# Input-range statistics rebuilt as grouped row and column energies for both operands, with a new K order, delayed output stores and an earlier prologue

A Trainium2 kernel in Tile, reviewed for correctness before it was run.

## The reference

~~~python
import numpy as np
def setup_inputs():
    m, k, n = 4096, 4096, 4096
    return {
        "a": np.random.randn(m, k).astype(np.float32),
        "b": np.random.randn(k, n).astype(np.float32),
    }
def reference(a: np.ndarray, b: np.ndarray) -> np.ndarray:
    x = np.matmul(a, b)
    return 0.5 * x * (1 + np.tanh(np.sqrt(2 / np.pi) * (x + 0.044715 * x**3)))
import ml_dtypes as _ml_dtypes
import numpy as _np
_setup_inputs, _reference = setup_inputs, reference
def setup_inputs():
    def given(v):
        return v.astype(_np.float32) if getattr(v, "dtype", None) == _np.float64 else v
    return {name: given(v) for name, v in _setup_inputs().items()}
def reference(**inputs):
    out = _reference(**inputs)
    one = not isinstance(out, (tuple, list))
    got = [_np.asarray(v).astype(t) for v, t in zip([out] if one else out, ['float32'])]
    return got[0] if one else tuple(got)
import numpy as _np_drawn
_drawn = setup_inputs
def setup_inputs():
    _np_drawn.random.seed(234168313)
    return _drawn()
~~~

## The kernel before

This version passed the check below.

~~~python
from contextlib import ExitStack
import concourse.bass as bass
import concourse.tile as tile
from concourse import mybir
from concourse._compat import with_exitstack
F32 = mybir.dt.float32
F16 = mybir.dt.float16
BF16 = mybir.dt.bfloat16
U32 = mybir.dt.uint32
I32 = mybir.dt.int32
ACT = mybir.ActivationFunctionType
ALU = mybir.AluOpType
AX = mybir.AxisListType
P = 128
Q = 32
NC = 512
KC = 1024
NJ = KC // P
RUN = KC // 4
RT = 4
TM = RT * P
AHEAD = 2
PRODUCTS = [
    ("Y", "11", ("12", "22", 1)),
    ("X", ("11", "12", -1), "22"),
    ("X", ("12", "22", -1), ("21", "22", 1)),
    ("X", ("11", "22", -1), ("11", "22", -1)),
    ("X", "22", ("21", "11", 1)),
    ("Y", ("22", "21", -1), "11"),
    ("Y", ("21", "11", -1), ("11", "12", 1)),
]
NP = len(PRODUCTS)
QPH = 4
SQUARE_MAX = 2.0**26
A_LOW, A_RATIO = 2.0**-8, 16.0
B_LOW, B_RATIO = 2.0**-13, 64.0
TOTAL_MAX = 2.0**60
def general_path(tc, a, b, out):
    nc = tc.nc
    M, K = a.shape
    _, N = b.shape
    NCHK = K // KC
    a_v = a.rearrange("(x mm) (c g r) -> c g mm x r", mm=Q, g=4, r=RUN)
    b_v = b.rearrange("(c p j) n -> c p j n", p=P, j=NJ)
    with ExitStack() as ctx:
        pool = ctx.enter_context(tc.tile_pool(name="gen", bufs=2))
        psum_pool = ctx.enter_context(tc.tile_pool(name="gps", bufs=2, space=bass.MemoryType.PSUM))
        with tc.For_i(0, N, NC) as n0:
            bc = pool.tile([P, NCHK, NJ, NC], BF16, name="gB", tag="gB")
            for c in range(NCHK):
                nc.gpsimd.dma_start(out=bc[:, c, :, :], in_=b_v[c, :, :, bass.ds(n0, NC)])
            for t in range(M // P):
                at = pool.tile([P, NCHK, NJ, P], BF16, name="gA", tag="gA")
                for c in range(NCHK):
                    s = pool.tile([P, 4, RUN], BF16, name="gS", tag="gS")
                    for g in range(4):
                        nc.gpsimd.dma_start(
                            out=s[g * Q : (g + 1) * Q, :, :], in_=a_v[c, g, :, 4 * t : 4 * t + 4, :]
                        )
                    nc.vector.transpose(
                        at[:, c, :, :].rearrange("p j (mb q) -> p j mb q", q=Q),
                        s.rearrange("p mb (q j) -> p j mb q", j=NJ),
                    )
                acc = psum_pool.tile([P, NC], F32, name="gacc", tag="gacc")
                for c in range(NCHK):
                    for j in range(NJ):
                        nc.tensor.matmul(
                            acc[:, :], at[:, c, j, :], bc[:, c, j, :],
                            start=(c == 0 and j == 0), stop=(c == NCHK - 1 and j == NJ - 1),
                        )
                y = pool.tile([P, NC], F32, name="gy", tag="gy")
                nc.scalar.activation(y[:, :], acc[:, :], ACT.Gelu_apprx_tanh)
                nc.sync.dma_start(out=out[t * P : (t + 1) * P, bass.ds(n0, NC)], in_=y[:, :])
@with_exitstack
def half_path(
    ctx: ExitStack,
    tc: tile.TileContext,
    a: bass.AP,
    b: bass.AP,
    out: bass.AP,
):
    nc = tc.nc
    M, K = a.shape
    _, N = b.shape
    MH, KH, NH = M // 2, K // 2, N // 2
    NMB = MH // TM
    NNB = NH // NC
    CH = KH // KC
    pool = ctx.enter_context(tc.tile_pool(name="sb", bufs=1))
    psum_pool = ctx.enter_context(tc.tile_pool(name="psum", bufs=1, space=bass.MemoryType.PSUM))
    dram_pool = ctx.enter_context(tc.tile_pool(name="dram", bufs=1, space=bass.MemoryType.DRAM))
    n_seg = M * K // (P * RUN)
    stat_a = pool.tile([P, n_seg], F32, name="stat_a", tag="stat_a")
    stat_b = pool.tile([P, 3, 2 * NNB], F32, name="stat_b", tag="stat_b")
    segments = iter(range(n_seg))
    checks = iter(range(2 * NNB))
    a_v = a.rearrange("(x mm) (c g r) -> c g mm x r", mm=Q, g=4, r=RUN)
    b_v = b.rearrange("(c p j) n -> c p j n", p=P, j=NJ)
    a_tiles, b_tiles = {}, {}
    a_slot = {"11": 0, "12": 1, "22": 2, "21": 3}
    b_slot = {"12": 0, "22": 1, "21": 2, "11": 3}
    staged = {}
    def load_a(mb, quad, c):
        ih, kh = int(quad[0]) - 1, int(quad[1]) - 1
        x0 = (ih * MH + mb * TM) // Q
        s = pool.tile([P, TM // Q, RUN], F16, name="stage", tag="stage", bufs=2)
        for g in range(4):
            nc.gpsimd.dma_start(
                out=s[g * Q : (g + 1) * Q, :, :],
                in_=a_v[kh * CH + c, g, :, x0 : x0 + TM // Q, :],
            )
        staged[mb, quad, c] = s
    def turn_a(mb, quad, c):
        s = staged.pop((mb, quad, c))
        t = pool.tile([P, NJ // 2, TM * 2], F16, name="aT", tag=f"aT{a_slot[quad]}{c}")
        src = s.bitcast(U32).rearrange("p mb (q jj) -> p jj mb q", q=Q)
        dst = t.bitcast(U32).rearrange("p jj (mb q) -> p jj mb q", q=Q)
        nc.vector.transpose(dst, src)
        a_tiles[mb, quad, c] = t
        for x in range(TM // Q):
            k = next(segments)
            junk = pool.tile([P, RUN], BF16, name="junk", tag="junk")
            nc.scalar.activation(
                junk[:, :], s[:, x, :], ACT.Square, accum_out=stat_a[:, k : k + 1]
            )
    def load_b(nb, quad, c):
        kh, jh = int(quad[0]) - 1, int(quad[1]) - 1
        n0 = jh * NH + nb * NC
        t = pool.tile([P, NJ, NC], F16, name="bR", tag=f"bR{b_slot[quad]}{c}")
        nc.gpsimd.dma_start(out=t[:, :, :], in_=b_v[kh * CH + c, :, :, n0 : n0 + NC])
        b_tiles[nb, quad, c] = t
    def part(tiles, blk, quad, q):
        t = tiles[blk, quad, q // 2].rearrange("p x y -> p (x y)")
        w = 4 * NC
        return t[:, (q % 2) * w : (q % 2 + 1) * w]
    energy, squares = {}, {}
    W = 2 * NC
    def square_b(nb, quad, c, h):
        src = b_tiles[nb, quad, c].rearrange("p x y -> p (x y)")[:, h * W : (h + 1) * W]
        half = quad[1]
        if half not in energy:
            t = energy[half] = pool.tile([P, W], BF16, name="energy", tag=f"energy{half}")
        else:
            t = pool.tile([P, W], BF16, name="square", tag="square", bufs=2)
            squares.setdefault(half, []).append(t)
        nc.scalar.activation(t[:, :], src, ACT.Square)
    def add_squares():
        for half in squares:
            for t in squares[half]:
                tt(energy[half], energy[half], t, ALU.add)
        squares.clear()
    def weigh_b():
        for half in sorted(energy):
            k, t = next(checks), energy[half]
            nc.vector.tensor_tensor(out=t[:, :NC], in0=t[:, :NC], in1=t[:, NC:], op=ALU.add)
            for r, op in enumerate((ALU.max, ALU.min, ALU.add)):
                nc.vector.tensor_reduce(
                    out=stat_b[:, r, k : k + 1], in_=t[:, :NC], axis=AX.X, op=op
                )
        energy.clear()
    def gather():
        s = pool.tile([P, 6], F32, name="seen", tag="seen")
        for r, op in enumerate((ALU.max, ALU.min, ALU.add)):
            nc.vector.tensor_reduce(out=s[:, r : r + 1], in_=stat_a[:, :], axis=AX.X, op=op)
            nc.vector.tensor_reduce(out=s[:, 3 + r : 4 + r], in_=stat_b[:, r, :], axis=AX.X, op=op)
        d = dram_pool.tile([P, 6], F32, name="seen_d", tag="seen_d")
        nc.sync.dma_start(out=d[:, :], in_=s[:, :])
        return d
    def verdict(d):
        row = {}
        for f in (0, 3):
            row[f] = pool.tile([P, W], BF16, name="row", tag=f"energy{1 + f // 3}").bitcast(F32)
            row[f] = row[f][0:1, : 3 * P].rearrange("o (p f) -> o p f", f=3)
            nc.sync.dma_start(
                out=row[f], in_=d.rearrange("(o p) f -> o p f", o=1)[:, :, f : f + 3]
            )
        v = pool.tile([1, 6], F32, name="v", tag="v")
        for r, op in enumerate((ALU.max, ALU.min, ALU.add)):
            for f in (r, 3 + r):
                nc.vector.tensor_reduce(
                    out=v[:, f : f + 1], in_=row[f - r][:, :, r], axis=AX.X, op=op
                )
        ok = pool.tile([1, 9], F32, name="ok", tag="ok")
        k = 0
        for f, low, ratio in ((0, A_LOW, A_RATIO), (3, B_LOW, B_RATIO)):
            for src, bound, op in (
                (f, SQUARE_MAX, ALU.is_le), (f + 1, low, ALU.is_ge), (f + 2, TOTAL_MAX, ALU.is_le)
            ):
                nc.vector.tensor_scalar(
                    out=ok[:, k : k + 1], in0=v[:, src : src + 1], scalar1=bound, scalar2=None, op0=op
                )
                k += 1
            nc.vector.tensor_scalar(
                out=v[:, f + 1 : f + 2], in0=v[:, f + 1 : f + 2], scalar1=ratio, scalar2=None, op0=ALU.mult
            )
            nc.vector.tensor_tensor(
                out=ok[:, k : k + 1], in0=v[:, f : f + 1], in1=v[:, f + 1 : f + 2], op=ALU.is_le
            )
            k += 1
        nc.vector.tensor_reduce(out=ok[:, 8:9], in_=ok[:, 0:8], axis=AX.X, op=ALU.min)
        flag = pool.tile([1, 1], I32, name="flag", tag="flag")
        nc.vector.tensor_copy(out=flag[:, :], in_=ok[:, 8:9])
        return flag
    sums = {}
    def make_sums(mb, nb, s, q):
        _, oa, ob = PRODUCTS[s]
        got = []
        for tiles, blk, o, tag in ((a_tiles, mb, oa, "aS"), (b_tiles, nb, ob, "bS")):
            if isinstance(o, str):
                got.append(part(tiles, blk, o, q))
                continue
            t = pool.tile([P, 4 * NC], F16, name=tag, tag=tag, bufs=AHEAD + 1)
            nc.vector.tensor_tensor(
                out=t[:, :], in0=part(tiles, blk, o[0], q), in1=part(tiles, blk, o[1], q),
                op=ALU.add if o[2] > 0 else ALU.subtract,
            )
            got.append(t)
        sums[mb, nb, s, q] = got
    groups = []
    order = list(range(NNB))
    for mb in range(NMB):
        groups += [(mb, nb) for nb in order]
        order = order[-1:] + order[:-1]
    banks = {}
    post = {}
    def multiply(gi, s, q):
        mb, nb = groups[gi]
        chain = PRODUCTS[s][0]
        first = q == 0 and (s == 0 or s == 1)
        sa, sb = sums.pop((mb, nb, s, q))
        sa = sa.rearrange("p (jj m e) -> p jj m e", jj=2, e=2)
        sb = sb.rearrange("p (kt n) -> p kt n", n=NC)
        for i in range(RT):
            if first:
                par = (gi + (chain == "Y")) % 2
                banks[chain, i] = psum_pool.tile([P, NC], F32, name=f"acc{chain}", tag=f"bank{par}{i}")
            for j in range(4):
                nc.tensor.matmul(
                    banks[chain, i][:, :],
                    sa[:, j // 2, i * P : (i + 1) * P, j % 2],
                    sb[:, j, :],
                    start=first and j == 0,
                    stop=q == QPH - 1 and j == 3,
                    skip_group_check=True,
                )
            if q == QPH - 1:
                settle(gi, s, i)
    def keep(tag, src, bufs):
        t = pool.tile([P, NC], F32, name=tag, tag=tag, bufs=bufs)
        nc.scalar.copy(out=t[:, :], in_=src[:, :])
        return t
    def emit(gi, i, ih, jh, y, src):
        mb, nb = groups[gi]
        nc.scalar.activation(y[:, :], src[:, :], ACT.Gelu_apprx_tanh)
        r0 = ih * MH + mb * TM + i * P
        c0 = jh * NH + nb * NC
        nc.sync.dma_start(out=out[r0 : r0 + P, c0 : c0 + NC], in_=y[:, :])
    def new_y():
        return pool.tile([P, NC], F32, name="y", tag="y", bufs=4)
    def tt(o, x, y, op):
        nc.vector.tensor_tensor(out=o[:, :], in0=x[:, :], in1=y[:, :], op=op)
    def settle(gi, s, i):
        X, Y = banks.get(("X", i)), banks.get(("Y", i))
        if s == 1:
            m5 = keep("m5", X, 2)
            y = new_y()
            tt(y, Y, m5, ALU.subtract)
            emit(gi, i, 0, 1, y, y)
        elif s == 2:
            post["x7", i] = keep("x7", X, RT)
        elif s == 3:
            x1 = post["x1", i] = keep("x1", X, RT)
            x7 = post["x7", i]
            tt(x7, x1, x7, ALU.subtract)
            tt(x1, Y, x1, ALU.subtract)
        elif s == 4:
            y = new_y()
            emit(gi, i, 0, 0, y, X)
            x1 = post["x1", i]
            tt(x1, X, x1, ALU.add)
        elif s == 5:
            y = new_y()
            tt(y, post.pop(("x1", i)), Y, ALU.subtract)
            emit(gi, i, 1, 0, y, y)
        elif s == 6:
            y = new_y()
            tt(y, Y, post.pop(("x7", i)), ALU.add)
            emit(gi, i, 1, 1, y, y)
    before = {}
    def at(gi, s, q, fn, *args):
        before.setdefault((gi * NP + s) * QPH + q, []).append((fn, args))
    def load_and_turn(gi, quad, c):
        load_a(0, quad, c)
        turn_a(0, quad, c)
    first = -AHEAD * QPH
    T0 = -3
    for c in range(CH):
        at(0, 0, T0 + 2 * c, load_a, 0, "11", c)
        at(0, 0, T0 + 2 * c, load_b, 0, "12", c)
        at(0, 0, T0 + 2 * c, load_b, 0, "22", c)
        at(0, 0, T0 + 2 * c, turn_a, 0, "11", c)
    for c in range(CH):
        at(0, 0, c, load_a, 0, "12", c)
        at(0, 0, 1 + 2 * c, turn_a, 0, "12", c)
    for c in range(CH):
        at(0, 0, 2 + c, load_a, 0, "22", c)
        at(0, 0, 2 + c, load_b, 0, "21", c)
        at(0, 1, 1 + 2 * c, turn_a, 0, "22", c)
    for c in range(CH):
        at(0, 1, c, load_b, 0, "11", c)
    for c in range(CH):
        at(0, 1, 2 + c, load_a, 0, "21", c)
        at(0, 2, 1 + 2 * c, turn_a, 0, "21", c)
    nxt_b = {"12": "22", "22": "21", "21": "12", "11": "11"}
    nxt_a = {"11": "12", "12": "22", "22": "11", "21": "21"}
    def move_slots(slots, nxt):
        old = dict(slots)
        for quad in slots:
            slots[quad] = old[nxt[quad]]
    for gi in range(len(groups) - 1):
        (mb, nb), (mb1, nb1) = groups[gi], groups[gi + 1]
        na, nbb = mb1 != mb, nb1 != nb
        if na:
            at(gi, 3, 0, move_slots, a_slot, nxt_a)
        if nbb:
            at(gi, 3, 0, move_slots, b_slot, nxt_b)
        for c in range(CH):
            if nbb:
                at(gi, 3, 2 * c + 1, load_b, nb1, "12", c)
                at(gi, 4, 2 * c + 1, load_b, nb1, "22", c)
                at(gi, 6, 2 * c + 1, load_b, nb1, "21", c)
            if na:
                at(gi, 4, c, load_a, mb1, "11", c)
                at(gi, 5, 2 * c, turn_a, mb1, "11", c)
                at(gi, 5, 2 * c + 1, load_a, mb1, "12", c)
                at(gi, 6, 2 * c, turn_a, mb1, "12", c)
                at(gi, 6, 2 * c + 1, load_a, mb1, "22", c)
                at(gi + 1, 0, 2 * c + 1, turn_a, mb1, "22", c)
                at(gi + 1, 1, c, load_a, mb1, "21", c)
                at(gi + 1, 3 + c, 0, turn_a, mb1, "21", c)
            if nbb:
                at(gi, 6, 2 * c + 1, load_b, nb1, "11", c)
    for mb in range(NMB):
        gi = mb * NNB + 1
        nb = groups[gi][1]
        pieces = [(quad, c, h) for quad in ("22", "12", "21", "11") for c in range(CH) for h in range(NJ // 2)]
        for x, piece in enumerate(pieces):
            n = x // 2 if x < 16 else x - 8
            at(gi, n // QPH, n % QPH, square_b, nb, *piece)
            at(gi, (n + 1) // QPH, (n + 1) % QPH, add_squares)
        at(gi, 6, 2, weigh_b)
    said = {}
    def ask():
        said["seen"] = gather()
    def answer():
        said["flag"] = verdict(said["seen"])
    def read():
        said["value"] = nc.values_load(
            said["flag"][0:1, 0:1], min_val=0, max_val=1,
            skip_runtime_bounds_check_because="a comparison's result",
        )
    at(len(groups) - 2, 0, 0, ask)
    at(len(groups) - 2, 3, 0, answer)
    at(len(groups) - 1, 0, 0, read)
    with tc.manual_schedule():
        steps = [(gi, s, q) for gi in range(len(groups)) for s in range(NP) for q in range(QPH)]
        for n in range(T0, len(steps)):
            for fn, args in before.get(n, ()):
                fn(*args)
            if 0 <= n + AHEAD < len(steps):
                gi, s, q = steps[n + AHEAD]
                make_sums(*groups[gi], s, q)
            if n >= 0:
                multiply(*steps[n])
    return said["value"]
def kernel_body(tc: tile.TileContext, a: bass.AP, b: bass.AP, out: bass.AP):
    stands = half_path(tc, a, b, out)
    with tc.If(stands == 0):
        general_path(tc, a, b, out)
_INS = ['a', 'b']
_OUTS = [((4096, 4096), 'float32')]
def kernel(**inputs):
    import numpy as _np
    import concourse.bacc as _bacc
    import concourse.tile as _tile
    from concourse import mybir as _mybir
    from concourse.bass_utils import run_bass_kernel_spmd as _run
    nc = _bacc.Bacc("TRN2", target_bir_lowering=False, num_devices=1)
    arrays, args = {}, []
    for name in _INS:
        a = _np.ascontiguousarray(inputs[name])
        if a.dtype.kind in "iu":
            a = a.astype(_np.int64)
        arrays[f"in_{name}_dram"] = a
        args.append(nc.dram_tensor(f"in_{name}_dram", a.shape, _mybir.dt.from_np(a.dtype), kind="ExternalInput").ap())
    for i, (shape, dtype) in enumerate(_OUTS):
        dt = _mybir.dt.from_np(_np.dtype(dtype))
        args.append(nc.dram_tensor(f"out_{i}_dram", shape, dt, kind="ExternalOutput").ap())
    with _tile.TileContext(nc) as tc:
        kernel_body(tc, *args)
    r = _run(nc, [arrays], core_ids=[0])
    got = tuple(r.results[0][f"out_{i}_dram"] for i in range(len(_OUTS)))
    return got[0]
~~~

## The change

The guard that decides whether the fp16 Strassen-Winograd result stands now measures both operands alike. It takes energies per row of `a` and per column of `b`, squared from the resident tiles by ScalarE, folded in bf16, block-transposed and summed over 32 partitions, so one bound and one ratio serve both. K is reordered inside each partition group's contiguous run of 256 K values, and `load_b` follows with eight DMAs. Output activations are queued in `waiting` and issued a little later, so ScalarE does not wait on a fresh VectorE result, and the first loads are issued earlier.

~~~diff
--- before.py
+++ after.py
@@ -31,10 +31,10 @@
 ]
 NP = len(PRODUCTS)
 QPH = 4
 SQUARE_MAX = 2.0**26
-A_LOW, A_RATIO = 2.0**-8, 16.0
-B_LOW, B_RATIO = 2.0**-13, 64.0
+SQUARE_MIN = 2.0**-6
+RATIO = 4.0
 TOTAL_MAX = 2.0**60
 def general_path(tc, a, b, out):
     nc = tc.nc
     M, K = a.shape
@@ -88,15 +88,16 @@
     CH = KH // KC
     pool = ctx.enter_context(tc.tile_pool(name="sb", bufs=1))
     psum_pool = ctx.enter_context(tc.tile_pool(name="psum", bufs=1, space=bass.MemoryType.PSUM))
     dram_pool = ctx.enter_context(tc.tile_pool(name="dram", bufs=1, space=bass.MemoryType.DRAM))
-    n_seg = M * K // (P * RUN)
-    stat_a = pool.tile([P, n_seg], F32, name="stat_a", tag="stat_a")
-    stat_b = pool.tile([P, 3, 2 * NNB], F32, name="stat_b", tag="stat_b")
-    segments = iter(range(n_seg))
-    checks = iter(range(2 * NNB))
+    NX = TM // Q
+    stats = {
+        which: pool.tile([P, 2 * n * NX], F32, name=f"stat_{which}", tag=f"stat_{which}")
+        for which, n in (("a", NMB), ("b", NNB))
+    }
+    checks = {which: iter(range(stats[which].shape[1] // NX)) for which in stats}
     a_v = a.rearrange("(x mm) (c g r) -> c g mm x r", mm=Q, g=4, r=RUN)
-    b_v = b.rearrange("(c p j) n -> c p j n", p=P, j=NJ)
+    b_v = b.rearrange("(c g jj q e) n -> c g e q jj n", g=4, q=Q, e=2, jj=NJ // 2)
     a_tiles, b_tiles = {}, {}
     a_slot = {"11": 0, "12": 1, "22": 2, "21": 3}
     b_slot = {"12": 0, "22": 1, "21": 2, "11": 3}
     staged = {}
@@ -112,58 +113,60 @@
         staged[mb, quad, c] = s
     def turn_a(mb, quad, c):
         s = staged.pop((mb, quad, c))
         t = pool.tile([P, NJ // 2, TM * 2], F16, name="aT", tag=f"aT{a_slot[quad]}{c}")
-        src = s.bitcast(U32).rearrange("p mb (q jj) -> p jj mb q", q=Q)
+        src = s.bitcast(U32).rearrange("p mb (jj q) -> p jj mb q", q=Q)
         dst = t.bitcast(U32).rearrange("p jj (mb q) -> p jj mb q", q=Q)
         nc.vector.transpose(dst, src)
         a_tiles[mb, quad, c] = t
-        for x in range(TM // Q):
-            k = next(segments)
-            junk = pool.tile([P, RUN], BF16, name="junk", tag="junk")
-            nc.scalar.activation(
-                junk[:, :], s[:, x, :], ACT.Square, accum_out=stat_a[:, k : k + 1]
-            )
     def load_b(nb, quad, c):
         kh, jh = int(quad[0]) - 1, int(quad[1]) - 1
         n0 = jh * NH + nb * NC
         t = pool.tile([P, NJ, NC], F16, name="bR", tag=f"bR{b_slot[quad]}{c}")
-        nc.gpsimd.dma_start(out=t[:, :, :], in_=b_v[kh * CH + c, :, :, n0 : n0 + NC])
+        for g in range(4):
+            for e in range(2):
+                nc.gpsimd.dma_start(
+                    out=t[g * Q : (g + 1) * Q, e::2, :],
+                    in_=b_v[kh * CH + c, g, e, :, :, n0 : n0 + NC],
+                )
         b_tiles[nb, quad, c] = t
     def part(tiles, blk, quad, q):
         t = tiles[blk, quad, q // 2].rearrange("p x y -> p (x y)")
         w = 4 * NC
         return t[:, (q % 2) * w : (q % 2 + 1) * w]
-    energy, squares = {}, {}
+    energy, squares = {}, []
     W = 2 * NC
-    def square_b(nb, quad, c, h):
-        src = b_tiles[nb, quad, c].rearrange("p x y -> p (x y)")[:, h * W : (h + 1) * W]
-        half = quad[1]
+    def square(which, blk, quad, c, h):
+        src = (a_tiles if which == "a" else b_tiles)[blk, quad, c]
+        src = src.rearrange("p x y -> p (x y)")[:, h * W : (h + 1) * W]
+        half = quad[which == "b"]
         if half not in energy:
             t = energy[half] = pool.tile([P, W], BF16, name="energy", tag=f"energy{half}")
         else:
             t = pool.tile([P, W], BF16, name="square", tag="square", bufs=2)
-            squares.setdefault(half, []).append(t)
+            squares.append((half, t))
         nc.scalar.activation(t[:, :], src, ACT.Square)
     def add_squares():
-        for half in squares:
-            for t in squares[half]:
-                tt(energy[half], energy[half], t, ALU.add)
+        for half, t in squares:
+            tt(energy[half], energy[half], t, ALU.add)
         squares.clear()
-    def weigh_b():
+    def weigh(which):
         for half in sorted(energy):
-            k, t = next(checks), energy[half]
-            nc.vector.tensor_tensor(out=t[:, :NC], in0=t[:, :NC], in1=t[:, NC:], op=ALU.add)
-            for r, op in enumerate((ALU.max, ALU.min, ALU.add)):
-                nc.vector.tensor_reduce(
-                    out=stat_b[:, r, k : k + 1], in_=t[:, :NC], axis=AX.X, op=op
-                )
+            k, t = next(checks[which]), energy[half]
+            pair = t.rearrange("p (m e) -> p e m", e=2) if which == "a" else t.rearrange("p (e m) -> p e m", e=2)
+            u = pool.tile([P, W], BF16, name="square", tag="square", bufs=2)
+            nc.vector.tensor_tensor(out=u[:, :NC], in0=pair[:, 0, :], in1=pair[:, 1, :], op=ALU.add)
+            nc.vector.transpose(u[:, NC:], u[:, :NC])
+            nc.vector.tensor_reduce(
+                out=stats[which][:, k * NX : (k + 1) * NX],
+                in_=u[:, NC:].rearrange("p (x q) -> p x q", q=Q), axis=AX.X, op=ALU.add,
+            )
         energy.clear()
     def gather():
         s = pool.tile([P, 6], F32, name="seen", tag="seen")
         for r, op in enumerate((ALU.max, ALU.min, ALU.add)):
-            nc.vector.tensor_reduce(out=s[:, r : r + 1], in_=stat_a[:, :], axis=AX.X, op=op)
-            nc.vector.tensor_reduce(out=s[:, 3 + r : 4 + r], in_=stat_b[:, r, :], axis=AX.X, op=op)
+            for f, which in ((r, "a"), (3 + r, "b")):
+                nc.vector.tensor_reduce(out=s[:, f : f + 1], in_=stats[which][:, :], axis=AX.X, op=op)
         d = dram_pool.tile([P, 6], F32, name="seen_d", tag="seen_d")
         nc.sync.dma_start(out=d[:, :], in_=s[:, :])
         return d
     def verdict(d):
@@ -181,18 +184,18 @@
                     out=v[:, f : f + 1], in_=row[f - r][:, :, r], axis=AX.X, op=op
                 )
         ok = pool.tile([1, 9], F32, name="ok", tag="ok")
         k = 0
-        for f, low, ratio in ((0, A_LOW, A_RATIO), (3, B_LOW, B_RATIO)):
+        for f in (0, 3):
             for src, bound, op in (
-                (f, SQUARE_MAX, ALU.is_le), (f + 1, low, ALU.is_ge), (f + 2, TOTAL_MAX, ALU.is_le)
+                (f, SQUARE_MAX, ALU.is_le), (f + 1, SQUARE_MIN, ALU.is_ge), (f + 2, TOTAL_MAX, ALU.is_le)
             ):
                 nc.vector.tensor_scalar(
                     out=ok[:, k : k + 1], in0=v[:, src : src + 1], scalar1=bound, scalar2=None, op0=op
                 )
                 k += 1
             nc.vector.tensor_scalar(
-                out=v[:, f + 1 : f + 2], in0=v[:, f + 1 : f + 2], scalar1=ratio, scalar2=None, op0=ALU.mult
+                out=v[:, f + 1 : f + 2], in0=v[:, f + 1 : f + 2], scalar1=RATIO, scalar2=None, op0=ALU.mult
             )
             nc.vector.tensor_tensor(
                 out=ok[:, k : k + 1], in0=v[:, f : f + 1], in1=v[:, f + 1 : f + 2], op=ALU.is_le
             )
@@ -248,8 +251,13 @@
     def keep(tag, src, bufs):
         t = pool.tile([P, NC], F32, name=tag, tag=tag, bufs=bufs)
         nc.scalar.copy(out=t[:, :], in_=src[:, :])
         return t
+    waiting = []
+    def flush():
+        for args in waiting:
+            emit(*args)
+        waiting.clear()
     def emit(gi, i, ih, jh, y, src):
         mb, nb = groups[gi]
         nc.scalar.activation(y[:, :], src[:, :], ACT.Gelu_apprx_tanh)
         r0 = ih * MH + mb * TM + i * P
@@ -262,11 +270,12 @@
     def settle(gi, s, i):
         X, Y = banks.get(("X", i)), banks.get(("Y", i))
         if s == 1:
             m5 = keep("m5", X, 2)
+            flush()
             y = new_y()
             tt(y, Y, m5, ALU.subtract)
-            emit(gi, i, 0, 1, y, y)
+            waiting.append((gi, i, 0, 1, y, y))
         elif s == 2:
             post["x7", i] = keep("x7", X, RT)
         elif s == 3:
             x1 = post["x1", i] = keep("x1", X, RT)
@@ -280,38 +289,39 @@
             tt(x1, X, x1, ALU.add)
         elif s == 5:
             y = new_y()
             tt(y, post.pop(("x1", i)), Y, ALU.subtract)
-            emit(gi, i, 1, 0, y, y)
+            flush()
+            waiting.append((gi, i, 1, 0, y, y))
         elif s == 6:
             y = new_y()
             tt(y, Y, post.pop(("x7", i)), ALU.add)
-            emit(gi, i, 1, 1, y, y)
+            flush()
+            waiting.append((gi, i, 1, 1, y, y))
     before = {}
     def at(gi, s, q, fn, *args):
         before.setdefault((gi * NP + s) * QPH + q, []).append((fn, args))
     def load_and_turn(gi, quad, c):
         load_a(0, quad, c)
         turn_a(0, quad, c)
-    first = -AHEAD * QPH
     T0 = -3
     for c in range(CH):
-        at(0, 0, T0 + 2 * c, load_a, 0, "11", c)
-        at(0, 0, T0 + 2 * c, load_b, 0, "12", c)
-        at(0, 0, T0 + 2 * c, load_b, 0, "22", c)
-        at(0, 0, T0 + 2 * c, turn_a, 0, "11", c)
+        at(0, 0, T0, load_a, 0, "11", c)
+        at(0, 0, T0, load_b, 0, "12", c)
+        at(0, 0, T0, load_b, 0, "22", c)
+        at(0, 0, T0 + 3 * c, turn_a, 0, "11", c)
     for c in range(CH):
-        at(0, 0, c, load_a, 0, "12", c)
-        at(0, 0, 1 + 2 * c, turn_a, 0, "12", c)
+        at(0, 0, 0, load_a, 0, "12", c)
+        at(0, 0, 2 + 2 * c, turn_a, 0, "12", c)
     for c in range(CH):
-        at(0, 0, 2 + c, load_a, 0, "22", c)
-        at(0, 0, 2 + c, load_b, 0, "21", c)
-        at(0, 1, 1 + 2 * c, turn_a, 0, "22", c)
+        at(0, 0, 3, load_a, 0, "22", c)
+        at(0, 0, 3, load_b, 0, "21", c)
+        at(0, 1, 2 + 2 * c, turn_a, 0, "22", c)
     for c in range(CH):
-        at(0, 1, c, load_b, 0, "11", c)
+        at(0, 1, 0, load_b, 0, "11", c)
     for c in range(CH):
-        at(0, 1, 2 + c, load_a, 0, "21", c)
-        at(0, 2, 1 + 2 * c, turn_a, 0, "21", c)
+        at(0, 1, 3, load_a, 0, "21", c)
+        at(0, 2, 2 + 2 * c, turn_a, 0, "21", c)
     nxt_b = {"12": "22", "22": "21", "21": "12", "11": "11"}
     nxt_a = {"11": "12", "12": "22", "22": "11", "21": "21"}
     def move_slots(slots, nxt):
         old = dict(slots)
@@ -340,16 +350,20 @@
                 at(gi + 1, 3 + c, 0, turn_a, mb1, "21", c)
             if nbb:
                 at(gi, 6, 2 * c + 1, load_b, nb1, "11", c)
     for mb in range(NMB):
-        gi = mb * NNB + 1
-        nb = groups[gi][1]
-        pieces = [(quad, c, h) for quad in ("22", "12", "21", "11") for c in range(CH) for h in range(NJ // 2)]
-        for x, piece in enumerate(pieces):
-            n = x // 2 if x < 16 else x - 8
-            at(gi, n // QPH, n % QPH, square_b, nb, *piece)
-            at(gi, (n + 1) // QPH, (n + 1) % QPH, add_squares)
-        at(gi, 6, 2, weigh_b)
+        for which, gi in (("b", mb * NNB + 1), ("a", mb * NNB + 2)):
+            blk = groups[gi][which == "b"]
+            pieces = [
+                (quad, c, h) for quad in ("22", "12", "21", "11")
+                for c in range(CH) for h in range(NJ // 2)
+            ]
+            n_two = len(pieces) - NP * QPH + 2
+            for x, piece in enumerate(pieces):
+                n = max(x // 2, x - n_two)
+                at(gi, n // QPH, n % QPH, square, which, blk, *piece)
+                at(gi, (n + 1) // QPH, (n + 1) % QPH, add_squares)
+            at(gi, 6, 2, weigh, which)
     said = {}
     def ask():
         said["seen"] = gather()
     def answer():
@@ -369,10 +383,12 @@
                 fn(*args)
             if 0 <= n + AHEAD < len(steps):
                 gi, s, q = steps[n + AHEAD]
                 make_sums(*groups[gi], s, q)
+            flush()
             if n >= 0:
                 multiply(*steps[n])
+        flush()
     return said["value"]
 def kernel_body(tc: tile.TileContext, a: bass.AP, b: bass.AP, out: bass.AP):
     stands = half_path(tc, a, b, out)
     with tc.If(stands == 0):
~~~

## The check

The check is the build for the chip, then a run in the instruction-level simulator with its race detector on. The run must end, and the outputs must be finite and agree with the reference within bounds. The ways it can end:

A. it passes
B. a data race: two accesses to the same memory (SBUF, PSUM or DRAM) that nothing orders, a PSUM bank conflict among them
C. a semaphore race: a wait that different increments can meet, or an increment or clear that is not ordered with a wait and can change what the wait sees
D. deadlock or hang: instructions wait on each other for ever, whether the build finds the cycle, the simulator stops, or the run times out
E. NaN or inf turns up in an output or on the way
F. wrong values: finite, but they differ from the reference by more than the check allows
G. a read of memory that was never written or still holds another tile's data, or an access out of bounds
H. the build refuses the kernel: no space, an operand or instruction that the hardware rules do not allow, or a check of the builder such as low-precision accumulation
I. the chip stops the program with an error

## The review, before the run

Sizes: NMB = NNB = 4, so there are 16 groups. Each has 7 products × 4 quarters = 28 steps. CH = 2, NX = 16, and `stats` holds two [128, 128] F32 tiles.

**K order.** `turn_a` splits words as `(jj q)`, so partition g·32+q holds k = 1024c + 256g + 64jj + 2q + e. `b_v` as `(c g jj q e)` gives the same k and puts it at `t[g*Q.., e::2]`, index 2jj+e. `multiply` reads `sa[:, j // 2, .., j % 2]` against `sb[:, j]`. These agree. `general_path` keeps its own views.

**Delayed emit.** At most one `y` is pending when the next is created, against `bufs=4`. `waiting` entries read only `y`, never a bank. Safe.

**Prologue.** Both "22" loads are issued at step 3, while "12" chunk 1 is turned at step 4, so three `stage` tiles want two slots. The gpsimd load must wait for a VectorE transpose whose data was requested earlier. That is back-pressure, not a cycle, provided the engines are ordered separately. The "21" loads at step 7 repeat the pattern.

**SBUF.** `aT` 64 KiB, `bR` 64, `stage` 16, `aS` and `bS` 24, F32 temporaries 28, energy and square 8, stats 1. This comes to about 205 KiB, less than before.

**Numerics.** Each statistic sums 1024 squares of normals: about 1024 ± 45, extremes roughly 840 to 1220. The ratio of 4 and both bounds hold. `tensor_reduce` writes F32.

**Square schedule.** `n_two` = 6, so 32 pieces occupy steps 0 to 25. The last `add_squares` is at step 26, just ahead of `weigh` in the same list. The two `square` slots suffice. The `b` squares finish before each `bR` slot is reloaded.

**Tail of the guard: the least trusted place.** The `a` pass runs in `gi = mb * NNB + 2`, so for mb = 3 it occupies group 14, from step 0 to `weigh` at (6, 2). The consumers did not move: `at(len(groups) - 2, 0, 0, ask)` and `at(len(groups) - 2, 3, 0, answer)` are also group 14. Previously `a` statistics ended by group 12 and `b` by group 13, so group 14 was free for the verdict.

Two things follow.

1. `verdict` creates its `row` tiles with `tag=f"energy{1 + f // 3}"`, meaning `energy1` and `energy2`, one slot each.
   - In group 14 the `a` pass first writes `energy2` at step 0 and `energy1` at step 4 (piece 8, quad "12"). Both are used until `weigh` at step 26.
   - The `row` DMA at step 12 needs those slots, so it must wait for `weigh`.
   - The `tensor_reduce` in `verdict` waits for that DMA. It sits on VectorE at step 12, ahead of the remaining `add_squares` and `weigh`, in program order under `tc.manual_schedule()`.
   - The Trainium skill's PSUM page states that VectorE's queue is strict FIFO, so `weigh` cannot overtake.
   - The cycle is: row DMA → release of energy → `weigh` → `verdict` reduce → row DMA. No extra slot breaks it, and slot allocation finds it at build.

2. `gather` at (14, 0, 0) reads all of `stats["a"]`, but columns 96 to 127 (k = 6 and 7) are written only at (14, 6, 2). That is a read of never-written SBUF, NaN in the simulator. If it ran on, the comparisons would fail and `general_path` would be taken. The simulator never gets this far if the build stops on the slots.

Earlier groups are fine: the `b` pass ends at (4mb+1, 6, 2) and the `a` pass begins at (4mb+2, 0, 0). Only the last block collides with the verdict.

**Remaining build risk.** The stepped slice `e::2` and a 2-D bf16 `transpose` on [128, 512] are new forms. Both look legal: four entries for either e, and 512 divides by 32.

Chances: A 3, B 1, C 1, D 77, E 4, F 2, G 8, H 3, I 1.

Forecast: D.

## The result

The version deadlocked.

~~~text
DeadlockException: Deadlock detected!
Tile row_11052 (needed by I-11053, InstDMACopy from kernel.py::177) is waiting for a slot of tag 'energy1' of pool 'sb' (bufs=1); all of that tag's slots are held by energy_10829.
Tile square_11130 (needed by I-11131, InstActivation from kernel.py::147) is waiting for a slot of tag 'square' (without tag= or offset=, a tile's tag is its name) of pool 'sb' (bufs=2); all of that tag's slots are held by square_11050, square_11107.
Tile bR_11150 (needed by I-11151, InstDMACopy from kernel.py::127) is waiting for a slot of tag 'bR01' of pool 'sb' (bufs=1); all of that tag's slots are held by bR_10428.
If the tiles on a line above must be live at the same time, raise bufs= for their tag or give some of them another tag.
  line 415, in kernel: with _tile.TileContext(nc) as tc:
~~~

## The repair

A later version passed the same check. Against the failing version:

~~~diff
--- before.py
+++ after.py
@@ -300,27 +300,20 @@
     before = {}
     def at(gi, s, q, fn, *args):
         before.setdefault((gi * NP + s) * QPH + q, []).append((fn, args))
-    def load_and_turn(gi, quad, c):
-        load_a(0, quad, c)
-        turn_a(0, quad, c)
     T0 = -3
-    for c in range(CH):
-        at(0, 0, T0, load_a, 0, "11", c)
-        at(0, 0, T0, load_b, 0, "12", c)
-        at(0, 0, T0, load_b, 0, "22", c)
-        at(0, 0, T0 + 3 * c, turn_a, 0, "11", c)
-    for c in range(CH):
-        at(0, 0, 0, load_a, 0, "12", c)
-        at(0, 0, 2 + 2 * c, turn_a, 0, "12", c)
-    for c in range(CH):
-        at(0, 0, 3, load_a, 0, "22", c)
-        at(0, 0, 3, load_b, 0, "21", c)
-        at(0, 1, 2 + 2 * c, turn_a, 0, "22", c)
-    for c in range(CH):
-        at(0, 1, 0, load_b, 0, "11", c)
-    for c in range(CH):
-        at(0, 1, 3, load_a, 0, "21", c)
-        at(0, 2, 2 + 2 * c, turn_a, 0, "21", c)
+    for step, quads in (
+        (-3, ("A11 0", "B12 0", "B22 0", "T11 0", "A11 1", "B12 1", "B22 1")),
+        (0, ("T11 1", "A12 0", "A12 1")),
+        (2, ("T12 0", "A22 0", "B21 0")),
+        (4, ("T12 1", "A22 1", "B21 1", "B11 0")),
+        (6, ("T22 0", "B11 1", "A21 0")),
+        (8, ("T22 1", "A21 1")),
+        (18, ("T21 0",)),
+        (20, ("T21 1",)),
+    ):
+        for what in quads:
+            fn = {"A": load_a, "B": load_b, "T": turn_a}[what[0]]
+            at(0, 0, step, fn, 0, what[1:3], int(what[4]))
     nxt_b = {"12": "22", "22": "21", "21": "12", "11": "11"}
     nxt_a = {"11": "12", "12": "22", "22": "11", "21": "21"}
     def move_slots(slots, nxt):
@@ -373,9 +366,9 @@
             said["flag"][0:1, 0:1], min_val=0, max_val=1,
             skip_runtime_bounds_check_because="a comparison's result",
         )
-    at(len(groups) - 2, 0, 0, ask)
-    at(len(groups) - 2, 3, 0, answer)
-    at(len(groups) - 1, 0, 0, read)
+    at(len(groups) - 1, 0, 0, ask)
+    at(len(groups) - 1, 2, 0, answer)
+    at(len(groups) - 1, 4, 0, read)
     with tc.manual_schedule():
         steps = [(gi, s, q) for gi in range(len(groups)) for s in range(NP) for q in range(QPH)]
         for n in range(T0, len(steps)):
~~~

## Which parts matter

Each of these was run through the same check:

- only the part of the repair at lines 303 to 323 (from `def load_and_turn(gi, quad, c):`) of the failing version: deadlocked, as before
- only the part of the repair at lines 376 to 378 (from `at(len(groups) - 2, 0, 0, ask)`) of the failing version: passed the check

## Why

The fault is a mismatch of schedule between two blocks. The change adds an "a" pass, `for which, gi in (("b", mb * NNB + 1), ("a", mb * NNB + 2))`. For mb = 3 that pass fills group 14. The guard's consumers stayed in the same group: `at(len(groups) - 2, 0, 0, ask)` and `at(len(groups) - 2, 3, 0, answer)`. In the version before, `a` statistics ended in group 12 and `b` in group 13, so group 14 was free.

Code order in group 14, by step (7 products × 4 quarters):

- Step 4: piece x = 8 (quad "12") creates the `energy1` tile. This is the last `energy1` tile before the verdict, so it is energy_10829.
- Step 12: `add_squares`, then the square of x = 18, then `answer`. `verdict` creates its first `row` tile with `tag=f"energy{1 + f // 3}"`, which is `energy1` with one slot. The numbers fit: square_11050, its activation, row_11052, I-11053.
- Steps 13 to 26: the remaining `add_squares`, then `weigh` at (14, 6, 2), the last use of the energy tile.

So the holder comes first, the waiter falls inside its life, and the holder's last use comes after the waiter. The row DMA waits for energy_10829 to be released, which needs `weigh` on VectorE. Ahead of `weigh` in VectorE's order stands verdict's `tensor_reduce`, which needs the row DMA. Under `tc.manual_schedule()` nothing steps past it, and the cycle closes.

The other two lines of the message are consequences. square_11050 and square_11107 are the squares of steps 12 and 13. Their readers are the `add_squares` of steps 13 and 14, behind the stuck reduce, so step 14's square_11130 finds no slot.

bR_11150 is the "12" chunk 1 load at (14, 3, 3). Twelve calls of `move_slots` bring "12" back to slot 0, hence `bR01`. The holder is the "22" chunk 1 tile. Its last readers are the `make_sums` of steps 12 and 13, issued after the step's `before` list and so also behind the reduce. More `bufs=` for `square` or `bR` would not break the cycle (not run).

The runs of parts decide the repair. Only lines 376 to 378 passed; only the prologue part deadlocked as before. With `ask` at (15, 0, 0), `answer` at (15, 2, 0) and `read` at (15, 4, 0), `weigh` at (14, 6, 2) precedes every `row` tile, and no square pass runs in group 15. That cures the cycle. `read` has to move too, because it uses `said["flag"]`, which `answer` sets.

The same lines cure a second fault. `gather` at (14, 0, 0) read all 128 columns of `stats["a"]`, while columns 96 to 127 (k = 6 and 7) are written only by `weigh` at (14, 6, 2). The deadlock stopped the build first, so no run shows how that read would have failed. Giving the `row` tiles a tag of their own, or moving `answer` and `read` without `ask`, would leave it in place (not run).

The prologue rewrite and the removal of `load_and_turn` have nothing to do with this deadlock. The failing version's prologue passes with lines 376 to 378 repaired. The changed K order, the eight-DMA `load_b` and the `waiting` queue are in the passing version unchanged.

## On a chip

The build stops, so no program reaches a chip; had the same waits been emitted it should hang there, since the Trainium skill's PSUM page gives VectorE a strict FIFO queue and `weigh` could not pass the stuck reduce (not run). With the slots alone repaired, the early `gather` could do harm in silence: by the code, the guard would judge the last 32 columns of `stats["a"]` from whatever bytes lay there (not run).

## The review in hindsight

The forecast was right, for the cause the tool reported. The deciding step was to ask who consumes the new pass and when: "The consumers did not move", followed by laying out group 14 by step and seeing that `row` borrows `energy1` and `energy2` between first square and `weigh`. The cycle written there matches the message's first line, and the run of lines 376 to 378 alone confirms it.

The prologue was judged "back-pressure, not a cycle", and that run bears it out, since it keeps the failing version's prologue.

Two flaws lie beside the decision. "No extra slot breaks it" is too wide if it speaks of raising `bufs=`: by the code, a second slot for `energy1` and `energy2` would free the row DMA from waiting for `weigh`, but 4 KiB more on about 205 KiB does not fit in about 208 KiB, and the early `gather` would remain (not run). On the unwritten columns, the review says "the comparisons would fail and `general_path` would be taken". Nothing printed shows how max, min or the comparisons treat NaN, and the deadlock came first, so that sentence should have been left as a read of unwritten memory with its outcome open.

The review also did not foresee the secondary waiters. "The two `square` slots suffice" holds while VectorE moves, but two steps after it stalls the next square finds both slots taken; this changes nothing in the verdict.

## What to carry to other kernels

When a producer pass is added or moved later in a hand-ordered schedule, write down the step of its last write and compare it with the step of every consumer of its result. When a tile borrows another tile's tag with one slot, check that the borrowing falls after the holder's last use in code order, for the last trip as well as the first. In a slot deadlock with several waiters, look for the one whose holder is released only by work queued behind it; the others may be mere consequences.
